# A change to a kernel

A Trainium2 kernel in raw Bass. Each change is traced through the code before it is run; then its result is given, and at the end why.

## The inputs

From the reference program:

~~~python
D_MODEL = 2048
BATCH = 1
SEQ = 512
DEPTH = 1
GRID_W = 64
CTX_LEN = 256
EPS = 1e-6
N_MOD = 6
M_HEADS = 4
M_HEAD_DIM = 256
M_WIDTH = M_HEADS * M_HEAD_DIM
M_CHUNK = 64
M_GATES = 4 * M_HEADS
M_COLS = 4 * M_WIDTH + M_GATES
CV_WIDTH = D_MODEL - M_WIDTH
CV_KSIZE = 31
CV_COLS = 2 * CV_WIDTH
D_MIX = M_WIDTH + CV_WIDTH
N_COLS = M_COLS + CV_COLS
PEER_HEADS = 8
PEER_NKEYS = 128
PEER_EXPERTS = PEER_NKEYS * PEER_NKEYS
PEER_QDIM = 256
PEER_HALF = PEER_QDIM // 2
PEER_TOPK = 16
PEER_BLOCK = 128
kernel_name = 'hybrid_mlstm_conformer_peer_dit'
_drawn_inputs = setup_inputs
def setup_inputs(seed: int = 0) -> dict:
    key = jax.random.key(seed)
    ks = jax.random.split(key, 24)
    D = D_MODEL
    def nrm(k, shape, s):
        return jax.random.normal(k, shape, jnp.float32) * s
    gate_base = jnp.concatenate([jnp.zeros((M_HEADS,), jnp.float32), jnp.linspace(3.0, 6.0, M_HEADS, dtype=jnp.float32),
                                 jnp.zeros((M_HEADS,), jnp.float32), jnp.linspace(3.0, 6.0, M_HEADS, dtype=jnp.float32)])
    return {
        'x': nrm(ks[0], (BATCH, SEQ, D), 1.0),
        'c': nrm(ks[1], (BATCH, D), 1.0),
        'ctx': nrm(ks[2], (BATCH, CTX_LEN, D), 1.0),
        'c_ctx': nrm(ks[3], (D,), 1.0),
        'w_mod': nrm(ks[4], (DEPTH, D, N_MOD * D), 0.5 * D ** -0.5),
        'b_mod': nrm(ks[5], (DEPTH, N_MOD * D), 0.02),
        'g_mix': 1.0 + nrm(ks[6], (DEPTH, D), 0.02),
        'g_ffn': 1.0 + nrm(ks[7], (DEPTH, D), 0.02),
        'w_in': nrm(ks[8], (DEPTH, D, N_COLS), D ** -0.5),
        'b_gate': gate_base + nrm(ks[9], (DEPTH, M_GATES), 0.1),
        'g_mhn': 1.0 + nrm(ks[10], (DEPTH, M_WIDTH), 0.02),
        'conv_w': nrm(ks[11], (DEPTH, CV_KSIZE, CV_WIDTH), CV_KSIZE ** -0.5),
        'conv_b': nrm(ks[12], (DEPTH, CV_WIDTH), 0.02),
        'cn_g': 1.0 + nrm(ks[13], (DEPTH, CV_WIDTH), 0.02),
        'cn_b': nrm(ks[14], (DEPTH, CV_WIDTH), 0.02),
        'w_out': nrm(ks[15], (DEPTH, D_MIX, D), D_MIX ** -0.5),
        'w_query': nrm(ks[16], (DEPTH, D, PEER_HEADS * PEER_QDIM), D ** -0.5),
        'sub_keys': nrm(ks[17], (DEPTH, 2, PEER_NKEYS, PEER_HALF), PEER_HALF ** -0.5),
        'u_emb': nrm(ks[18], (DEPTH, PEER_EXPERTS, D), D ** -0.5),
        'v_emb': nrm(ks[19], (DEPTH, PEER_EXPERTS, D), 1.0),
        'g_final': 1.0 + nrm(ks[20], (D,), 0.02),
    }
def setup_inputs(seed=0):
    import zlib
    import numpy as np
    out = dict(_drawn_inputs(seed))
    spreads = {}
    factors = {'g_mix': 3.34,
     'g_mhn': 67.899,
     'conv_b': 4.159,
     'cn_g': 56.284,
     'cn_b': 60.404,
     'g_final': 23.435,
     'g_ffn': 11.752}
    for name, (base, spread) in spreads.items():
        noise = np.random.default_rng([zlib.crc32(name.encode()), seed]).standard_normal(out[name].shape)
        drawn = base * np.exp(spread * noise) if base else spread * noise
        out[name] = __import__('jax').numpy.asarray(drawn.astype(out[name].dtype))
    for name, factor in factors.items():
        out[name] = (out[name] * factor).astype(out[name].dtype)
    return out
~~~

## The kernel

This version passes the check below. Parts that the changes do not touch are left out, as marked.

~~~python
import concourse.bass as bass
from concourse import mybir
from contextlib import ExitStack
F32 = mybir.dt.float32
F32R = mybir.dt.float32r
BF16 = mybir.dt.bfloat16
U32 = mybir.dt.uint32
ALU = mybir.AluOpType
ACT = mybir.ActivationFunctionType
AX = mybir.AxisListType
P = 128
D = 2048
# ... lines 13 to 17 left out
NB = 512
# ... lines 19 to 30 left out
PH, NK, TOPK = 8, 128, 16
SLOTS = PH * TOPK
# ... lines 33 to 36 left out
CHUNK = 64
JD = LT - 1
TD = JD * P
CHUNKS = TD // CHUNK
GROUP = 4
GROUPS = NK // GROUP
PRE = 44
CHUNK_UNITS = 12
GROUPS_AT = (0, 0, 2, 1, 2, 1, 2, 2, 1, 2, 1, 2)
# ... lines 46 to 58 left out
def hybrid_layer(nc, x, c, ctx_in, c_ctx, w_mod, b_mod, g_mix, g_ffn, w_in, b_gate, g_mhn, conv_w, conv_b,
# ... lines 60 to 67 left out
    neuron_dram = nc.dram_tensor("neurons", [NK, NK, TD], F32)
    x2_dram = nc.dram_tensor("x_after_mixer", [T, D], F32)
    with ExitStack() as ctx:
        def sem(name):
            return ctx.enter_context(nc.semaphore(name))
        def region(name, words, stack=ctx):
            return stack.enter_context(nc.sbuf_tensor(name, [P, words], F32))
        ident = region("ident", P)[:, :]
        mean_w = region("mean_w", P)[:, :]
        iota = region("iota", P)[:, :]
# ... lines 78 to 111 left out
        with ExitStack() as search:
# ... lines 113 to 116 left out
            small = region("small", 2096, search)[:, :]
            region("h2_rows_place", 2048, search)
            tiny = region("tiny", 2873, search)[:, :]
        with ExitStack() as tables:
            region("scores_place", 16384, tables)
            onehot = region("onehot", 3072, tables)[:, :].rearrange("p (g s w n) -> p g s w n", g=2, s=4, w=3)
            expT = region("expT", 2 * TD, tables)[:, :].rearrange("p (w t) -> p w t", w=2)
        with ExitStack() as gather:
            region("h2_hi_dense_place", 6144, gather)
            rows_a = region("rows_a", D, gather)[:, :]
            region("b1_place", 12288, gather)
            region("h2_lo_dense_place", 6144, gather)
            rows_b = region("rows_b", D, gather)[:, :]
            region("split_place", 8192 + 2096, gather)
            rows_c = region("rows_c", D, gather)[:, :]
        with ExitStack() as sweep:
            acc = region("acc", JD * D, sweep)[:, :].rearrange("p (j n) -> p j n", j=JD)
            region("rows_a_place", D, sweep)
            weigh = region("weigh", 4 * GROUP * TD, sweep)[:, :].rearrange("p (s w n) -> p s w n", s=2, w=2)
            a_split = region("a_split", 4 * GROUP * TD, sweep)[:, :]\
                .rearrange("p (s h a t) -> p s h a t", s=2, h=2, t=TD)
# ... lines 138 to 188 left out
        h2_sparse = top[:, 10264:12312]
        rstd_diag = tiny[:, 2240:2752].rearrange("p (i t) -> p i t", i=LT)
        gathered_rows = [rows_a, rows_b, rows_c]
# ... lines 192 to 196 left out
        nval = small[:, 1536:1664]
# ... lines 198 to 203 left out
        pos_a = tiny[:, 480:576].bitcast(U32).rearrange("p (i h k) -> p i h k", i=JD, k=TOPK)
        pos_b = tiny[:, 576:672].bitcast(U32).rearrange("p (i h k) -> p i h k", i=JD, k=TOPK)
        match_b = [tiny[:, 672 + i * NB:672 + (i + 1) * NB].rearrange("p (h a c) -> p h a c", h=2, c=TOPK)
                   for i in range(2)]
        gate = tiny[:, 672:1184].rearrange("p (j h k) -> p j h k", j=LT, k=TOPK)
        gate_s = tiny[:, 1056:1184]
        gate_hi, gate_lo, gate_rest = tiny[:, 672:1056], tiny[:, 1184:1568], tiny[:, 1568:1952]
        neuron_out = tiny[:, 1952:1952 + 2 * TD].rearrange("p (s t) -> p s t", s=2)
        def pair_sums(j, b):
            return B1[:, j * D + b * 4 * NK:j * D + (b + 1) * 4 * NK].rearrange("p (h a c) -> p h a c", h=2, c=TOPK)
        stage = B1[:, 0:8192].rearrange("p (i t) -> p i t", t=CHUNK)
        x2_sparse, y_sparse = rows_a, rows_b
        square_s = weigh[:, 0, :, :].rearrange("p w n -> p (w n)")
        bank = ctx.enter_context(nc.psum_tensor("bank", [P, 8, 512], F32))
        ssq, rms, rstd = stat[:, 0:6], stat[:, 6:12], stat[:, 12:18]
        hssq, hrms, hrstd = stat[:, 18:34], stat[:, 34:50], stat[:, 50:66]
        ssq2, rms2, rstd2 = stat[:, 66:70], stat[:, 70:74], stat[:, 74:78]
        ssq3, rms3, rstd3 = stat[:, 78:82], stat[:, 82:86], stat[:, 86:90]
        consts_made = sem("consts_made")
        c_loaded = sem("c_loaded")
        rows_loaded = sem("rows_loaded")
# ... lines 225 to 316 left out
        hi_made = sem("hi_made")
        split_made = sem("split_made")
        split_used = sem("split_used")
        q_copied = sem("q_copied")
        score_full = sem("score_full")
        score_copied = sem("score_copied")
        h2s_made = sem("h2s_made")
        iota_copied = sem("iota_copied")
        topk = sem("topk")
        idx_made = sem("idx_made")
        gathered = [sem(f"gathered{s}") for s in range(3)]
        rows_used = sem("rows_used")
        soft_in = sem("soft_in")
        soft_exp = sem("soft_exp")
        slots_made = sem("slots_made")
# ... lines 332 to 335 left out
        onehot_used = sem("onehot_used")
        gbank_free = sem("gbank_free")
        table_stored = sem("table_stored")
# ... lines 339 to 359 left out
        def split_hi(act, r):
# ... lines 361 to 364 left out
            nc.scalar.activation(weight_slot(r).bitcast(F32R), ring[:, at, :, :].rearrange("p k n -> p (k n)"),
                                 ACT.Copy).then_inc(whi_made, 1)
# ... lines 367 to 373 left out
        def _(sp):
            def rows(w, q):
# ... lines 376 to 462 left out
            for r in range(U0):
# ... lines 464 to 467 left out
                else:
                    sp.wait_ge(split_made, 2 * (r - 3))
                    sp.dma_start(ring[:, q, :, :], cols(w_query, q, b * NB)).then_inc(quarter_full[q], 16)
# ... lines 471 to 488 left out
            def sweep_loads(i, first=False, last=False):
                for k in range(8):
                    if k == 2 and last:
                        sp.wait_ge(rows_used, 2 * SLOTS)
                        sp.dma_start(x2_sparse, x2_dram[TD:T, :]).then_inc(x2s_loaded, 16)
# ... lines 494 to 500 left out
            sp.wait_ge(table_stored, 16 + 16 * CHUNKS)
            for b in range(2):
                sp.wait_ge(neuron_stored[b], 16 * (NK // 2 - 8))
# ... lines 504 to 507 left out
            for b in range(2):
                sp.wait_ge(neuron_stored[b], 16 * (NK // 2))
# ... lines 510 to 518 left out
            sp.dma_start(out[0, TD:T, :], y_sparse).then_inc(out_stored, 16)
# ... lines 520 to 526 left out
        def _(pool):
# ... lines 528 to 551 left out
            def glu_product(half, c, dst):
                nc.gpsimd.tensor_tensor(out=dst, in0=glu[:, 0, c, :].rearrange("p (r w) -> p r w", w=GRID_W),
                                        in1=glu[:, 1, c, :].rearrange("p (r w) -> p r w", w=GRID_W),
                                        op=ALU.mult).then_inc(glu_used, 1)
# ... lines 556 to 582 left out
            for h in range(HEADS):
                pool.wait_ge(s_copied, 6 * (h + 1))
                for s in range(6):
                    hi = T if s >= LT else (s + 1) * P
                    pool.wait_ge(w_made, 12 * h + 6 + s + 1)
                    nc.gpsimd.tensor_tensor(probT[:, 1, s, 0:hi], probT[:, 1, s, 0:hi], scoreT[:, s, 0:hi],
                                            op=ALU.mult).then_inc(p_back_made, 1)
# ... lines 590 to 629 left out
            for j in range(LT):
                pool.wait_ge(wo_step, 4 * 8)
                pool.dma_start(x2_dram[j * P:(j + 1) * P, :], x2[:, j, :]).then_inc(x2_stored, 16)
            def gather_rows(n):
                if n == 0:
                    pool.wait_ge(split_used, 2 * U0)
                if n == 2:
                    pool.wait_ge(h2s_made, 1)
                if n < SLOTS and n % 32 == 0:
                    pool.wait_ge(idx_made, n // 32 + 1)
                if n >= 3:
                    pool.wait_ge(rows_used, n - 2)
                pool.indirect_dma_start(gathered_rows[n % 3], None, u_rows[:, :] if n < SLOTS else v_emb[0, :, :],
                                        bass.IndirectOffsetOnAxis(row_idx[:, n % SLOTS:n % SLOTS + 1], 0))\
                    .then_inc(gathered[n % 3], 16)
            for r in range(1, V0 + NK):
                rest_half(r, 0)
                rest_half(r, 1)
                if 0 <= r - (U0 + 2) < SLOTS:
                    gather_rows(r - (U0 + 2))
                for m in range(SLOTS):
# ... lines 651 to 653 left out
        def _(act):
            act.dma_start(vec_rows[0:16, :], c[0, :].rearrange("(k p) -> k p", p=P)).then_inc(c_loaded, 16)
            act.dma_start(vec_rows[16:32, :], c_ctx[:].rearrange("(k p) -> k p", p=P)).then_inc(c_loaded, 16)
            act.dma_start(mix_rows[0:32, :], b_mod[0, 0:2 * D].rearrange("(r n) -> r n", n=P)).then_inc(rows_loaded, 16)
# ... lines 658 to 693 left out
            for k in range(KT):
                act.wait_ge(modulated1, 2 * (k + 1))
                nc.scalar.activation(hT_hi[:, k, :].bitcast(F32R), xT[:, k, :], ACT.Copy).then_inc(h_hi, 1)
# ... lines 697 to 710 left out
            act.dma_start(bias_rows, b_mod[0, 2 * D:].rearrange("(r n) -> r n", n=P)).then_inc(rows_loaded, 16)
            act.dma_start(keysT, keys_t[:, :, :]).then_inc(rows_loaded, 16)
            act.dma_start(gate_b, b_gate[0, :].unsqueeze(1)).then_inc(rows_loaded, 16)
            def take_rows(b):
# ... lines 715 to 717 left out
                nc.scalar.activation(row_acc[b % 4], bank[:, 3 + 4 * (b % 2), :], ACT.Copy).then_inc(row_taken, 1)
            def store_rows(g):
                act.wait_ge(row_meaned, g + 1)
                nc.scalar.activation(row_place, bank[:, 2 + 4 * g, :], ACT.Copy, scale=float(CW)).then_inc(mrow_made, 1)
# ... lines 722 to 724 left out
            def copy_row(b, n, buf):
# ... lines 726 to 728 left out
                nc.scalar.activation(buf[:, b % 2, :], bank[:, n, :], ACT.Copy).then_inc(mrow_made, 1)
# ... lines 730 to 735 left out
            def empty_set(j):
# ... lines 737 to 747 left out
                buf = spill_q
                if j < 6:
                    nc.scalar.activation(buf, src, ACT.Copy, scale=HD ** -0.5).then_inc(set_free, 1)
                else:
                    nc.scalar.activation(buf, src, ACT.Sigmoid).then_inc(set_free, 1)
                act.wait_ge(set_free, 2 + j + 1)
                dst = q_dram if j < 6 else o_dram
                act.dma_start(dst[:, 4 * (j % 2):4 * (j % 2) + 4, :], buf).then_inc(spill_stored, 16)
# ... lines 756 to 768 left out
            def empty_kv(n):
# ... lines 770 to 772 left out
                for b in BANK_ORDER:
# ... lines 774 to 780 left out
                    nc.scalar.activation(dst, src, ACT.Copy).then_inc(kv_free, 1)
# ... lines 782 to 787 left out
            def gate_steps(step):
# ... lines 789 to 802 left out
                elif step == 1:
# ... lines 804 to 814 left out
                    nc.scalar.activation(grow[3], grow[2], ACT.Exp, scale=-1.0).then_inc(gate_act, 1)
                    act.wait_ge(gate_act, 2)
                    nc.scalar.activation(grow[4], grow[3], ACT.Ln, bias=one_col[0:64, :]).then_inc(gate_act, 1)
                elif step == 2:
                    act.wait_ge(gate_dve, 5)
                    nc.scalar.activation(grow[1], grow[2], ACT.Exp, scale=-1.0).then_inc(gate_act, 1)
# ... lines 821 to 851 left out
            for h in range(HEADS):
                for s in range(6):
# ... lines 854 to 857 left out
                    nc.scalar.activation(scoreT[:, s, :], bank[:, s % 2, :], ACT.Copy).then_inc(s_copied, 1)
                for d in range(2):
# ... lines 860 to 863 left out
                    for s in range(6):
                        g = g_col[:, s, r:r + 1]
                        if s >= LT:
                            last = nc.scalar.activation(probT[:, d, s, :], bank[:, 2 + d, :], ACT.Exp, bias=g,
                                                        scale=-1.0)
                        else:
                            lo, hi = ((s + 1) * P, T) if d == 0 else (0, s * P)
                            if hi > lo:
                                nc.scalar.activation(probT[:, d, s, lo:hi], bank[:, 2 + d, lo:hi], ACT.Exp, bias=g,
                                                     scale=-1.0)
# ... lines 874 to 892 left out
            nc.scalar.activation(hrms, hssq, ACT.Sqrt, bias=eps_col, scale=1.0 / HD).then_inc(h_rms, 1)
            act.wait_ge(quarter_used, weights_used(WO_R))
            split_hi(act, WO_R + 2)
            for f in range(8):
                act.wait_ge(ht_mixed, f + 1)
                nc.scalar.activation(mix_hi[:, f, :].bitcast(F32R), oT[:, f, :], ACT.Copy).then_inc(ht_hi, 1)
            split_hi(act, WO_R + 3)
            def square2(j, b, step):
# ... lines 901 to 904 left out
                nc.scalar.activation(square2_out, x2[:, j, b * NB:(b + 1) * NB], ACT.Square,
                                     accum_out=hssq[:, 4 * j + b:4 * j + b + 1]).then_inc(x2_squared, 1)
# ... lines 907 to 920 left out
            for j in range(LT):
                square2(j, 3, 24 + 2 * j + 2)
                act.wait_ge(x2_squared, 12 + j + 1)
                nc.scalar.activation(rms2[:, j:j + 1], hssq[:, 4 * j + 3:4 * j + 4], ACT.Sqrt, bias=ssq2[:, j:j + 1],
                                     scale=1.0 / D).then_inc(x2_rms, 1)
            def h2_part(k):
                act.wait_ge(tr2_full, k + 1)
                nc.scalar.activation(h2_hi[:, k, :, :].bitcast(F32R),
                                     bank[:, k % 4, :].rearrange("p (j t) -> p j t", j=LT), ACT.Identity,
                                     bias=h2_shift[:, k:k + 1], scale=h2_scale[:, k:k + 1]).then_inc(tr2_hi, 1)
            def copy_query(b):
                s = 4 - 4 * (b % 2)
                nc.scalar.activation(query[:, b % 2, :, :], bank[:, s:s + 4, :], ACT.Copy).then_inc(q_copied, 1)
            def copy_scores(b):
# ... lines 935 to 937 left out
                s = 4 - 4 * (b % 2)
                for m in range(4):
                    last = nc.scalar.activation(score[:, :, 4 * b + m, :],
                                                bank[:, s + m, :].rearrange("p (j n) -> p j n", j=LT), ACT.Copy)
                last.then_inc(score_copied, 1)
            def copy_h2():
                act.wait_ge(score_copied, 4)
                nc.scalar.activation(bank[:, 0:4, :], h2_sparse.rearrange("p (b n) -> p b n", b=4), ACT.Copy)\
                   .then_inc(h2s_made, 1)
            for k in range(3):
                h2_part(k)
            act.wait_ge(quarter_full[1], landed + 16)
            hi_half(1, 0)
            hi_half(1, 1)
            for r in range(U0):
                for h in range(2):
# ... lines 954 to 964 left out
                    copy_query(r // 4)
                if r % 4 == 1 and r > 4:
                    copy_scores(r // 4 - 1)
            def store_neurons(n, s):
# ... lines 969 to 989 stand in the diff
                if wait:
                    act.wait_ge(neuron_stored[q % 2], unit * 8 + (-8 * (q % 2)))
# ... lines 992 to 1002 stand in the diff
            act.wait_ge(soft_in, 1)
            nc.scalar.activation(gate, gate, ACT.Exp).then_inc(soft_exp, 1)
            for q in range(4):
                neurons(PRE - 4 + q, q)
                if q:
                    act.wait_ge(slotT_full, q)
                    nc.scalar.activation(expT[:, q - 1, :] if q < 3 else gate_rest, bank[:, 6, 0:TD], ACT.Copy)\
                        .then_inc(slotT_made, 1)
# ... lines 1011 to 1023 stand in the diff
            def a_hi(s, group):
                act.wait_ge(weighed, group + 1)
                nc.scalar.activation(a_split[:, s, 0, :, :].bitcast(F32R),
                                     weigh[:, s, 0, :].rearrange("p (a t) -> p a t", t=TD), ACT.Copy)\
                    .then_inc(a_hi_made, 1)
            for k in range(PRE + CHUNKS * CHUNK_UNITS, NK):
                if k == NK - 2:
                    a_hi(0, 0)
                neurons(k, k % 4)
            def sweep_unit(unit, q):
                for h in range(2):
                    next_hi(unit + NK, q, h)
            for k in range(8):
                sweep_unit(k, k % 4)
                if k % 4 == 1:
                    a_hi((k // 4 + 1) % 2, k // 4 + 1)
                if k == 0:
                    store_neurons(NK - 1, 1)
                    for j in range(JD):
                        act.dma_start(x2_dense[:, j, :], x2_dram[j * P:(j + 1) * P, :]).then_inc(last_rows, 16)
                if k == 3:
                    act.wait_ge(rows_used, SLOTS)
                    nc.scalar.activation(nval, nval, ACT.Gelu).then_inc(nval_gelu, 1)
                if k == 6:
                    act.wait_ge(act_made, 1)
                    for b in range(2):
                        act.wait_ge(neuron_stored[b], 16 * (NK // 2))
                    act.dma_start(g_final_row, g_final[:].partition_broadcast(P)).then_inc(last_rows, 16)
                    for i in range(LT):
                        act.dma_start(ga2_part[i], mod_dram[3 * D + i * NB:3 * D + (i + 1) * NB].partition_broadcast(P))\
# ... lines 1054 to 1070 left out
            for o in range(4 * JD):
# ... lines 1072 to 1075 left out
                nc.scalar.activation(square_s[:, D:D + NB], acc[:, j, q * NB:(q + 1) * NB], ACT.Square,
                                     accum_out=hssq[:, 4 * j + q:4 * j + q + 1]).then_inc(y_squared, 1)
                if q == 3:
                    act.wait_ge(y_step, 2)
                    act.wait_ge(y_squared, o + 1)
                    nc.scalar.activation(rms3[:, j:j + 1], hssq[:, 4 * j + 3:4 * j + 4], ACT.Sqrt,
                                         bias=ssq3[:, j:j + 1], scale=1.0 / D).then_inc(x_rms, 1)
        @block.vector
        def _(dve):
            dve.sem_inc(mod_bank_free, 2)
            dve.wait_ge(csig_made, 1)
            nc.vector.tensor_tensor(c_silu, bank[:, 0, 0:32], c_sig, ALU.mult).then_inc(dve_a, 1)
            dve.wait_ge(dve_a, 1)
            nc.vector.tensor_copy(c_rep.rearrange("p k (v r) -> p k v r", v=2),
                                  c_silu.rearrange("p (v k) -> p k v", v=2).unsqueeze(3)
                                  .to_broadcast([P, KT, 2, 16])).then_inc(crep_made, 1)
# ... lines 1092 to 1100 left out
            def normalise(i):
# ... lines 1102 to 1104 left out
                nc.vector.tensor_scalar(x_slot[i], x_slot[i], rstd[:, i:i + 1], None, ALU.mult).then_inc(h_made, 1)
# ... lines 1106 to 1116 left out
            nc.vector.scalar_tensor_tensor(mod_col[:, KT:2 * KT, :], mod_col[:, KT:2 * KT, :], 1.0,
                                           mix_col[:, 32:48].unsqueeze(2).to_broadcast([P, KT, 2]), ALU.add,
                                           ALU.mult).then_inc(dve_a, 1)
# ... lines 1120 to 1125 left out
            for k in range(KT):
                for v, at in enumerate((slice(0, T), slice(T, L))):
                    nc.vector.tensor_scalar(xT[:, k, at], xT[:, k, at], mod_col[:, KT + k, v:v + 1],
                                            mod_col[:, k, v:v + 1], ALU.mult, ALU.add).then_inc(modulated1, 1)
# ... lines 1130 to 1132 left out
            def sum_rows(r):
                b, q = r // 4, r % 4
                rows = bank[:, 3 + 4 * (b % 2), :]
                if q == 0:
                    dve.wait_ge(set_free, b + 3)
                for kk in range(QT):
# ... lines 1139 to 1141 left out
                    if q == 0 and kk == 0:
                        nc.vector.tensor_scalar(rows, ring[:, 3, kk, :], factor, None, ALU.mult).then_inc(row_added, 1)
# ... lines 1144 to 1162 left out
            for pair in range(CTILES // 2):
                dve.wait_ge(glu_done, pair + 1)
                for tap in range(TAPS):
                    for cc in range(2):
# ... lines 1167 to 1175 left out
                        else:
                            dve.wait_ge(conv_step, n - 1)
                            nc.vector.scalar_tensor_tensor(y, u, w, y, ALU.mult, ALU.add).then_inc(conv_step, 1)
# ... lines 1179 to 1199 left out
            nc.vector.tensor_tensor_scan(grow[3], one_col[0:64, :].to_broadcast([64, L]), grow[5], 0.0, ALU.mult,
                                         ALU.add).then_inc(gate_dve, 1)
# ... lines 1202 to 1206 left out
            nc.vector.tensor_tensor(grow[2], grow[3], grow[5], ALU.add).then_inc(gate_dve, 1)
# ... lines 1208 to 1239 left out
            def product(h, s):
# ... lines 1241 to 1243 left out
                nc.vector.tensor_tensor(probT[:, 0, s, lo:T], probT[:, 0, s, lo:T], scoreT[:, s, lo:T],
                                        ALU.mult).then_inc(p_made, 1)
            def head_square(h, j):
# ... lines 1247 to 1250 left out
                nc.vector.tensor_tensor_reduce(out=gate_w, in0=hs, in1=hs, scale=1.0, scalar=0.0,
                                               op0=ALU.mult, op1=ALU.add,
                                               accum_out=hssq[:, 4 * j + h:4 * j + h + 1])\
# ... lines 1254 to 1258 left out
            for h in range(HEADS):
# ... lines 1260 to 1266 left out
                for d in range(2):
                    for j in range(LT):
# ... lines 1269 to 1284 left out
                        if d == 0:
                            nc.vector.tensor_scalar(hs, nb[:, 0:HD], inverse, None, ALU.mult).then_inc(num_free, 1)
# ... lines 1287 to 1308 left out
            nc.vector.tensor_tensor(bias_rows, bias_rows, row_parts[:, 0, :], ALU.add).then_inc(rows_summed, 1)
# ... lines 1310 to 1313 left out
            for f in range(8):
# ... lines 1315 to 1319 left out
                nc.vector.scalar_tensor_tensor(oT[:, f, :], bank[:, 4 + f % 4, :], chan_col[:, 24 + f:25 + f],
                                               oT[:, f, :], ALU.mult, ALU.mult).then_inc(ht_mixed, 1)
# ... lines 1322 to 1329 left out
            def gate_out(b, j):
                nc.vector.tensor_tensor(bank[:, 4 * (b % 2) + j, :], bank[:, 4 * (b % 2) + j, :],
                                        ga1_row[:, b * NB:(b + 1) * NB], ALU.mult).then_inc(wo_step, 1)
            def add_out(b, j):
                part = x2[:, j, b * NB:(b + 1) * NB]
                nc.vector.tensor_tensor(part, part, bank[:, 4 * (b % 2) + j, :], ALU.add).then_inc(wo_step, 1)
# ... lines 1336 to 1352 left out
            nc.vector.tensor_scalar(ssq2, ssq2, 1.0 / D, EPS, ALU.mult, ALU.add).then_inc(a2_made, 1)
# ... lines 1354 to 1372 left out
            for k in range(KT):
                dve.wait_ge(tr2_hi, k + 1)
                part = bank[:, k % 4, :]
# ... lines 1376 to 1380 left out
                if k == 4:
                    nc.vector.scalar_tensor_tensor(h2_sparse, x2[:, LT - 1, :], rstd2[:, LT - 1:LT], sc2_row,
                                                   ALU.mult, ALU.mult).then_inc(a2_made, 1)
                if k == 6:
                    dve.wait_ge(a2_made, 8)
                    nc.vector.tensor_tensor(h2_sparse, h2_sparse, sh2_row, ALU.add).then_inc(h2_made, 1)
            sparse_bank = bank[:, 0:4, :]
            dots_done = [0]
            def dot(n):
                dots_done[0] = n + 1
                dve.wait_ge(gathered[n % 3], 16 * (n // 3 + 1))
                if n == 0:
                    dve.wait_ge(h2s_made, 1)
                rows = gathered_rows[n % 3].rearrange("p (b n) -> p b n", b=4)
                nc.vector.tensor_tensor_reduce(out=rows, in0=sparse_bank, in1=rows, scale=1.0, scalar=0.0,
                                               op0=ALU.mult, op1=ALU.add, accum_out=nval[:, n:n + 1])\
                    .then_inc(rows_used, 1)
            done = [0]
            def put(ins):
                ins.then_inc(topk, 1)
                done[0] += 1
            def top16(jobs):
                start = done[0]
                n = len(jobs)
                for k, (src, val, idx) in enumerate(jobs):
                    put(nc.vector.max(val[:, 0:8], src))
                for k, (src, val, idx) in enumerate(jobs):
                    dve.wait_ge(topk, start + k + 1)
                    put(nc.vector.max_index(idx[:, 0:8], val[:, 0:8], src))
                for k, (src, val, idx) in enumerate(jobs):
# ... lines 1411 to 1456 left out
            def sparse_search(b):
                search([LT - 1], b)
                hh = slice(2 * b, 2 * b + 2)
                nc.vector.scalar_tensor_tensor(row_idx[:, 32 * b:32 * b + 32],
                                               exp1[:, LT - 1, hh, :].rearrange("p h k -> p (h k)"), float(NK),
                                               exp2[:, LT - 1, hh, :].rearrange("p h k -> p (h k)"), ALU.mult,
                                               ALU.add).then_inc(idx_made, 1)
# ... lines 1464 to 1479 left out
            put(nc.vector.tensor_reduce(soft[:, 0:32], gate_g, AX.X, ALU.add))
# ... lines 1481 to 1483 left out
            nc.vector.tensor_tensor(gate_g, gate_g, soft[:, 32:64].unsqueeze(2).to_broadcast([P, LT * PH, TOPK]),
                                    ALU.mult).then_inc(slots_made, 1)
            for n in range(PRE - 7, PRE - 3):
                dot(n)
            dve.wait_ge(slotT_made, 3)
            nc.vector.tensor_copy(gate_hi.bitcast(F32R), gate_rest).then_inc(gate_parts, 1)
# ... lines 1490 to 1514 stand in the diff
                dve.wait_ge(weigh_full[g % 2], 32 * (g // 2 + 1))
                neurons = weigh[:, g % 2, 0, :].rearrange("p (a c t) -> p a c t", a=GROUP, t=CHUNK)
                gates = weigh[:, g % 2, 1, :].rearrange("p (c a t) -> p a c t", a=GROUP, t=CHUNK)
                nc.vector.tensor_tensor(neurons, neurons, gates, ALU.mult).then_inc(weighed, 1)
            def rest_group(g):
                dve.wait_ge(a_hi_made, g + 1)
                nc.vector.tensor_tensor(a_split[:, g % 2, 1, :, :].bitcast(F32R),
                                        weigh[:, g % 2, 0, :].rearrange("p (a t) -> p a t", t=TD),
# ... lines 1523 to 1529 left out
            def flush(unit, j):
                src = full_bank(unit, j)
                part = acc[:, j, (unit % 4) * NB:(unit % 4 + 1) * NB]
                if unit < 4:
                    nc.vector.tensor_copy(part, src).then_inc(sum_free, 1)
                    return
                dve.wait_ge(sum_free, JD * (unit - 4) + j + 1)
                nc.vector.tensor_tensor(part, part, src, ALU.add).then_inc(sum_free, 1)
            def merge(unit, j):
                q = unit % 4
                o = JD * q + j
                part = acc[:, j, q * NB:(q + 1) * NB]
                flush(unit, j)
                dve.wait_ge(sum_free, JD * unit + j + 1)
                nc.vector.tensor_tensor(part, part, ga2_part[q], ALU.mult).then_inc(merge_step, 1)
# ... lines 1545 to 1547 left out
            def finish(j):
# ... lines 1549 to 1551 left out
                for h in range(2):
                    at = slice(h * 1024, (h + 1) * 1024)
                    nc.vector.scalar_tensor_tensor(acc[:, j, at], acc[:, j, at], rstd3[:, j:j + 1], g_final_row[:, at],
                                                   ALU.mult, ALU.mult).then_inc(y_made, 1)
            def add_rows(m):
                n = SLOTS + m
                dve.wait_ge(gathered[n % 3], 16 * (n // 3 + 1))
                rows = gathered_rows[n % 3].rearrange("p (b n) -> p b n", b=4)
                if m == 0:
                    nc.vector.tensor_scalar(sparse_bank, rows, act_s[:, 0:1], None, ALU.mult).then_inc(rows_used, 1)
                    return
                dve.wait_ge(rows_used, n)
                nc.vector.scalar_tensor_tensor(sparse_bank, rows, act_s[:, m:m + 1], sparse_bank, ALU.mult, ALU.add)\
                    .then_inc(rows_used, 1)
            weigh_group(0)
            dot(NK - 5)
            rest_group(0)
            dot(NK - 4)
            rows_added = 0
            for unit in range(NK):
                g = unit // 4
                flush_here = merge if g == GROUPS - 1 else flush
                flush_here(unit, 0)
                if unit % 4 == 0 and g + 1 < GROUPS:
                    weigh_group(g + 1)
                if unit < 3:
                    dot(NK - 3 + unit)
                if unit == 3:
                    dve.wait_ge(nval_gelu, 1)
                    nc.vector.tensor_tensor(act_s, nval, gate_s, ALU.mult).then_inc(act_made, 1)
                    dve.wait_ge(act_made, 1)
                flush_here(unit, 1)
                if unit % 4 == 2 and g + 1 < GROUPS:
                    rest_group(g + 1)
                while rows_added < SLOTS and 3 + rows_added - rows_added // 8 <= unit:
                    add_rows(rows_added)
                    rows_added += 1
                if unit == NK - 11:
                    dve.wait_ge(last_rows, 16 * (JD + 1 + LT))
                    dve.wait_ge(rows_used, 2 * SLOTS)
# ... lines 1592 to 1595 left out
                if unit == NK - 9:
                    dve.wait_ge(s_step, 1)
                    dve.wait_ge(x2s_loaded, 16)
                    nc.vector.tensor_tensor(y_sparse, y_sparse, x2_sparse, ALU.add).then_inc(s_step, 1)
# ... lines 1600 to 1608 left out
                if unit == NK - 2:
                    dve.wait_ge(y_squared, 3 * JD)
                    nc.vector.tensor_reduce(ssq3[:, 0:JD], hssq[:, 0:4 * JD].rearrange("p (j q) -> p j q", q=4)[:, :, 0:3],
                                            AX.X, ALU.add).then_inc(y_step, 1)
# ... lines 1613 to 1618 left out
        def _(pe):
            mm = nc.tensor.matmul
# ... lines 1621 to 1749 left out
            def norm_pass(made, count, src):
                pe.wait_ge(made, count)
# ... lines 1752 to 1903 left out
            def scores(b):
                pe.wait_ge(q_copied, b + 1)
                for m in range(4):
                    for j in range(LT):
                        last = mm(bank[:, 4 - 4 * (b % 2) + m, j * P:(j + 1) * P],
# ... lines 1909 to 1913 left out
                query_unit(r)
                if r % 4 == 1 and r >= 4:
                    scores(r // 4 - 1)
            def gate_group(count, buf):
# ... lines 1918 to 1926 stand in the diff
                    pe.wait_ge(gelu_made, unit + (-1))
                for h in range(2):
                    if h < len(groups):
                        gate_group(*groups[h])
                    pe.wait_ge(split_made, unit * 2 + (2 * U0 + h + 1))
                    for k in range(h * 8, h * 8 + 8):
                        last = mm3(bank[:, 4 + q % 2, 0:TD].rearrange("p (j t) -> p j t", t=P),
                                   [split[:, q % 2, w, k * P:(k + 1) * P] for w in range(2)],
                                   [h2_hi[:, k, 0:JD, :], h2_lo[:, k, 0:JD, :]], k == 0, k == KT - 1)
                    last.then_inc(split_used, 1)
# ... lines 1937 to 1957 left out
            pe.sem_inc(onehot_used, 2)
            with pe.Fori(0, CHUNKS) as chunk:
                group = 0
                for k in range(CHUNK_UNITS):
                    groups = [(chunk * 16 + (g + 1), g % 2) for g in range(group, group + GROUPS_AT[k])]
# ... lines 1963 to 1966 left out
            def sums(unit, k, a_count, first=False):
                pe.wait_ge(a_split_made, a_count)
                s = k // 4 % 2
                for j in range(JD):
                    o = JD * k + j
                    if first and o < 2:
                        pe.wait_ge(gelu_made, NK - 1 + o)
                    elif first and o == 2:
                        pe.wait_ge(gbank_free, 1 + 16 * CHUNKS)
# ... lines 1976 to 2013 left out
~~~

## The check

Each version is built for the chip and then run in the instruction-level simulator with its race detector on. The run must end, and the outputs must be finite and agree with the reference within bounds. A version can fail by a data race, a semaphore race, a deadlock, NaN or inf, wrong values, a read of memory that it has not written, or a refusal by the build. The simulator fills memory that was never written with NaN and refuses most reads of bytes that still belong to an earlier tile.

## Change 1, to the kernel above

~~~diff
--- before.py
+++ after.py
@@ -969,21 +969,14 @@
                 act.wait_ge(gelu_made, n + 1)
                 act.dma_start(neuron_dram[bass.ds(n, 1), :, :].rearrange("a p t -> p (a t)"), neuron_out[:, s, :])\
                    .then_inc(neuron_stored[s], 16)
-            def stage_group(count, at):
-                act.wait_ge(onehot_used, count)
-                nc.scalar.activation(stage[:, :, at:at + 4].rearrange("p i t -> p t i"),
-                                     bank[:, 6, :].rearrange("p (t i) -> p t i", t=4), ACT.Copy)\
-                    .then_inc(gbank_free, 1)
             def next_hi(unit, q, h):
                 if h == 0:
                     act.wait_ge(quarter_full[(q + 2) % 4], unit * 4 + (landed + 16 * (U0 // 4) + 16 - 4 * q
                                                                         + 16 * ((q + 2) // 4)))
                 act.wait_ge(split_used, unit * 2 + (2 * U0 + h + 1))
                 hi_half((q + 2) % 4, h)
-            def neurons(unit, q, groups=(), store=True, wait=True):
+            def neurons(unit, q, store=True, wait=True):
                 for h in range(2):
-                    if h < len(groups):
-                        stage_group(*groups[h])
                     next_hi(unit, q, h)
                 if store:
                     store_neurons(unit + (-1), (q + 1) % 2)
@@ -992,11 +985,11 @@
                 nc.scalar.activation(neuron_out[:, q % 2, :], bank[:, 4 + q % 2, 0:TD], ACT.Gelu)\
                     .then_inc(gelu_made, 1)
             for q in range(4):
-                neurons(q, q, (), q > 0, q > 1)
+                neurons(q, q, q > 0, q > 1)
                 if q == 1:
                     copy_scores(3)
                     copy_h2()
-                    nc.scalar.activation(bank[:, 7, 0:P], iota, ACT.Copy).then_inc(iota_copied, 1)
+                    nc.scalar.activation(bank[:, 4, TD:NB], iota, ACT.Copy).then_inc(iota_copied, 1)
             with act.Fori(1, PRE // 4 - 1) as i:
                 for q in range(4):
                     neurons(i * 4 + q, q)
@@ -1011,13 +1004,8 @@
             act.sem_inc(gbank_free, 1)
             act.sem_inc(table_stored, 16)
             with act.Fori(0, CHUNKS) as chunk:
-                group = 0
                 for k in range(CHUNK_UNITS):
-                    if GROUPS_AT[k] and group == 0:
-                        act.wait_ge(table_stored, chunk * 16 + 16)
-                    groups = [(chunk * 16 + (2 + g + 1), 4 * g) for g in range(group, group + GROUPS_AT[k])]
-                    neurons(chunk * CHUNK_UNITS + (PRE + k), k % 4, groups)
-                    group += GROUPS_AT[k]
+                    neurons(chunk * CHUNK_UNITS + (PRE + k), k % 4)
                 act.wait_ge(gbank_free, chunk * 16 + (1 + 16))
                 act.dma_start(gate_dram[bass.ds(chunk, 1), :, :, :].rearrange("a p i t -> p (a i t)"),
                               stage.rearrange("p i t -> p (i t)")).then_inc(table_stored, 16)
@@ -1490,25 +1478,38 @@
             dve.wait_ge(gate_parts, 1)
             nc.vector.tensor_tensor(gate_lo.bitcast(F32R), gate_rest, gate_hi, ALU.subtract).then_inc(gate_parts, 1)
             dve.wait_ge(gate_parts, 2)
-            iota_bank = bank[:, 7, 0:P]
+            iota_bank = bank[:, 4, TD:NB]
+            gate_parts_at = tiny[:, 672:1696].rearrange("p (h w) -> p h w", h=2)
             def onehots(grp):
                 dve.wait_ge(onehot_used, grp + 1)
                 for s in range(4):
                     tok = slice(4 * grp + s, 4 * grp + s + 1)
-                    nc.vector.tensor_scalar(onehot[:, grp % 2, s, 0, :].bitcast(F32R), iota_bank, expT[:, 0, tok],
+                    nc.vector.tensor_scalar(onehot[:, grp % 2, s, 0, :].bitcast(F32R), iota_bank, expT[:, 1, tok],
                                             None, ALU.is_equal)
-                    for part, gates in enumerate((gate_hi, gate_lo)):
-                        last = nc.vector.tensor_scalar(onehot[:, grp % 2, s, 1 + part, :].bitcast(F32R), iota_bank,
-                                                       expT[:, 1, tok], gates[:, tok], ALU.is_equal, ALU.mult)
+                    last = nc.vector.scalar_tensor_tensor(
+                        onehot[:, grp % 2, s, 1:3, :].bitcast(F32R), iota_bank.unsqueeze(1).to_broadcast([P, 2, P]),
+                        expT[:, 0, tok], gate_parts_at[:, :, tok].to_broadcast([P, 2, P]), ALU.is_equal, ALU.mult)
                 last.then_inc(onehot_made, 1)
+            def stage_group(grp):
+                at = 4 * (grp % 16)
+                dve.wait_ge(onehot_used, grp + 3)
+                if at == 0:
+                    dve.wait_ge(table_stored, 16 * (grp // 16 + 1))
+                parts = bank[:, 6:8, :].rearrange("p b (t h i) -> p (b t) i h", h=2, i=P)
+                nc.vector.tensor_reduce(stage[:, :, at:at + 4].rearrange("p i t -> p t i"), parts, AX.X, ALU.add)\
+                    .then_inc(gbank_free, 1)
             dve.wait_ge(iota_copied, 1)
             dve.wait_ge(score_full, 4)
             group = 0
             for unit in range(PRE, PRE + CHUNKS * CHUNK_UNITS):
                 for _ in range(GROUPS_AT[(unit - PRE) % CHUNK_UNITS]):
                     onehots(group)
+                    if group % 16:
+                        stage_group(group - 1)
                     group += 1
                 dot(unit - 3)
+                if (unit - PRE) % CHUNK_UNITS == CHUNK_UNITS - 1:
+                    stage_group(group - 1)
             for unit in range(PRE + CHUNKS * CHUNK_UNITS, NK - 2):
                 dot(unit - 3)
             def weigh_group(g):
@@ -1918,9 +1919,10 @@
                 pe.wait_ge(onehot_made, count)
                 pe.wait_ge(gbank_free, count)
                 for s in range(4):
-                    for part in range(2):
-                        last = mm(bank[:, 6, s * NK:(s + 1) * NK], onehot[:, buf, s, 1 + part, :].bitcast(F32R),
-                                  onehot[:, buf, s, 0, :].bitcast(F32R), start=part == 0, stop=part == 1)
+                    last = mm(bank[:, 6 + s // 2, (s % 2) * 2 * NK:(s % 2 + 1) * 2 * NK],
+                              onehot[:, buf, s, 0, :].bitcast(F32R),
+                              onehot[:, buf, s, 1:3, :].rearrange("p h n -> p (h n)").bitcast(F32R),
+                              start=True, stop=True)
                 last.then_inc(onehot_used, 1)
             def neurons(unit, q, groups=(), wait=True):
                 if wait:
~~~

### Trace

1. The diff, in order.
- ACT: `stage_group` is removed, and `neurons` loses its `groups` argument (bank 6, `stage`, `onehot_used`, `gbank_free`).
- ACT: the iota copy moves from `bank[:, 7, 0:P]` to `bank[:, 4, TD:NB]`, which is bank 4, columns 384 to 511.
- ACT chunk loop: the `table_stored` wait and the group lists go. The `gbank_free` wait and the DMA of `stage` stay.
- DVE: `iota_bank` moves and `gate_parts_at` is added. The one-hots swap `expT` roles, and the two gated ones become one `scalar_tensor_tensor`.
- DVE: a new `stage_group` reduces banks 6 and 7 into `stage`, and its calls are placed in the unit loop.
- PE: two accumulating matmuls of 128 columns per token become one of 256 columns, spread over banks 6 and 7.

2. Orientation. A matmul gives `lhsT.T @ rhs`. Before, lhsT was the gated one-hot of `expT[:, 1]` and rhs the one-hot of `expT[:, 0]`. Now lhsT is slot 0, made from `expT[:, 1, tok]`, and rhs is slots 1:3, made from `expT[:, 0, tok]` times a gate. Output partitions still carry index 1 and columns index 0. The gate has only moved to the other factor, so hi plus lo gives the same sum.

3. Gate addressing. `gate_parts_at = tiny[:, 672:1696]` with h=2 has rows of 512. Row 0 starts at 672 (`gate_hi`, 672:1056) and row 1 at 1184 (`gate_lo`, 1184:1568). Tokens run from 0 to 383, so both stay inside their parts. Both are written before `dve.wait_ge(gate_parts, 2)`. The new instruction has one PSUM tensor (`iota_bank`) and SBUF for the rest, within the limit of one PSUM tensor input. The shapes are all [P, 2, 128].

4. PSUM layout. Token s goes to bank `6 + s // 2`, columns `(s % 2) * 256` onward: s=0 at bank 6, 0:256; s=1 at 256:512; s=2 and s=3 likewise in bank 7. No matmul crosses a bank. The second `start=True` in a bank clears bits, but no later matmul accumulates on the first output, and data survive. The reduction view `p b (t h i) -> p (b t) i h` has (b t) step 256, i step 1, h step 128. It sums hi and lo for four tokens into [P, 4, 128], matching `stage[:, :, at:at+4]` rearranged. Output is fp32. This closes.

5. Counts for `gbank_free`. ACT adds 1, and DVE adds 1 per group. PE group 0 waits for 1, group 1 for 2 (stage 0), and group 95 for 96 (stage 94). Could ACT's and DVE's increments be confused? DVE's first one follows `onehot_used >= 3`, which needs PE group 0, which itself waited for ACT's 1. They are ordered.

6. Counts for `onehot_used`. PE first adds 2. Group g ends at g+3, and `stage_group(grp)` waits for `grp + 3`: 3 for group 0, 53 for group 50, 98 for group 95. `onehots(grp)` waits for grp+1, so group grp-2 is finished and its buffer is free.

7. Reuse of `stage`. Group 0 waits `table_stored >= 16` (ACT's own increment). Group 16 waits for 32, reached after the DMA of chunk 0. Group 80 waits for 96. ACT issues the DMA of chunk c after `gbank_free >= 16c + 17`, which is stage 16c+15. The removed ACT wait is replaced in full.

8. Is there a cycle? `GROUPS_AT` sums to 16. At k=2 DVE makes groups 0 and 1, then stages 0; at k=3 it makes 2 and stages 1; at k=11 it makes 14 and stages 13, makes 15 and stages 14, runs `dot`, then stages 15. PE group g needs one-hots g and stage g-1, and DVE issues stage g-1 straight after one-hots g. Stage g-1 itself needs only one-hots g-1 and stage g-2. Pool's gather for row n waits `rows_used >= n - 2`, which is dots through n-3. Reaching the split for unit u passes gather u-3 and so needs dots only through u-6, while DVE already did dot u-4. ACT reaches its chunk-end `gbank_free` wait after its own unit work, including the hi halves two units ahead. No cycle shows. The bodies of `rest_half` are left out, and the same allowance rests on their unchanged counts.

9. Later overwriting. Sweep output 0 overwrites bank 4 after `gelu_made`. PE has by then waited for all 96 `onehot_made` counts, so the last iota read is complete. Bank 6 waits `gbank_free >= 97`, and bank 7 follows it in PE program order. These bytes are safe.

10. Who else uses bank 4 while iota lives there? PE's `neurons` writes `bank[:, 4 + q % 2, 0:TD]`, which is bank 4 in every even unit, on all 128 partitions. ACT's GELU reads `bank[:, 4 + q % 2, 0:TD]`. DVE reads `bank[:, 4, TD:NB]` eight times per group of one-hots. The bytes are disjoint: 0:384 against 384:512. `start` clears only written bits of the bank, so iota keeps its values and nothing turns wrong through data alone.

11. Does anything keep those accesses apart in time? Take unit 46 (k=2). PE waits for `gelu_made`, `onehot_made` and `split_made`, then streams matmuls into bank 4. After `onehots(1)` DVE waits only `onehot_used >= 3` for stage 0. Group 0 is issued before the first half of unit 46's neuron matmuls. Once that count comes, DVE stages 0 and runs `dot(43)`. For unit 47 it starts `onehots(2)` with `onehot_used >= 3`, already met. PE may still be in unit 46 writing bank 4. No DVE wait in the loop that makes the one-hots names `split_used` or `gelu_made`. The reverse is free as well: PE waits for group counts, not for DVE to leave bank 4 with the one-hots of a later group.

12. The same test for ACT against DVE: the GELU of unit 46 waits on PE's unit, while DVE may be reading iota for a later group. No semaphore separates the two reads of bank 4.

13. The ACT write of iota: it comes after `neurons(1, ...)` and `copy_h2()`. PE unit 2 targets bank 4 and waits `gelu_made >= 1`, already given by unit 0. So PE may write bank 4, 0:384, while ACT writes columns 384:512. This pair comes earliest and is also unordered.

14. Does disjointness of columns excuse it? The Trainium skill's PSUM page says that any two of TensorE, ScalarE and VectorE on one bank and 32-partition quadrant at once raise `PSUM_COLLISION`, reads against reads and disjoint columns included, and that guarding goes by bank and not by address. Before the change iota had bank 7 to itself, with neurons in 4 and 5 and gates in 6.

15. Weighing. Arithmetic, counts, layout and slot reuse hold. The fault is the shared bank 4: first the ACT iota write against PE's unit 2, then DVE's iota reads against PE's even units and ACT's GELU. The overlap recurs over 72 units; a conflict is very likely if the detector judges by bank. The remaining doubt is whether it judges disjoint columns of one bank as a conflict. The forecast is a PSUM bank conflict.

Verdict before the run: it fails with a data race (chance of passing: 27 in 100).

### Result

The version failed with a data race.

~~~text
PsumBankConflict: PSUM bank conflict (core 0): Activation WRITE(bank) and the earlier PE WRITE(bank) both use PSUM bank 4, partitions 0-31, and nothing orders them: the earlier instruction is PE instruction #5438 and engine Activation is only synchronized with PE instructions through #5398.
Prior Instruction I-16696 :  PE Matmult out=[dt.float32@bank_set+2048:[[4096, 128], [1, 384]]] in=[dt.float32r@h2_hi_set+1664:[[8192, 128], [2048, 3], [1, 128]], dt.float32r@split_set+1664:[[8192, 128], [1, 128]]] start_tensor_calc=False stop_tensor_calc=False tile_size=(128, 128) tile_position=(0, 0) 
Current Instruction I-4087 : ACT Activation out=[dt.float32@bank_set+2432:[[4096, 128], [1, 128]]] in=[dt.float32@iota_set:[[128, 128], [1, 128]], 0, 1, 0] func=ActivationFunctionType.Copy  update:S[iota_copied]++1
~~~

## Trying a fix

Step 13 found this pair. PE's write at bank_set+2048, 384 columns, and ACT's `iota` copy at +2432, 128 columns, share bank 4. Steps 11 and 12 expose DVE's reads likewise. No bank is spare; the one-hots can read `iota` from SBUF, with `iota_copied` kept for order.

~~~diff
--- before.py
+++ after.py
@@ -990,5 +990,5 @@
                     copy_scores(3)
                     copy_h2()
-                    nc.scalar.activation(bank[:, 4, TD:NB], iota, ACT.Copy).then_inc(iota_copied, 1)
+                    act.sem_inc(iota_copied, 1)
             with act.Fori(1, PRE // 4 - 1) as i:
                 for q in range(4):
@@ -1479,5 +1479,5 @@
             nc.vector.tensor_tensor(gate_lo.bitcast(F32R), gate_rest, gate_hi, ALU.subtract).then_inc(gate_parts, 1)
             dve.wait_ge(gate_parts, 2)
-            iota_bank = bank[:, 4, TD:NB]
+            iota_bank = iota
             gate_parts_at = tiny[:, 672:1696].rearrange("p (h w) -> p h w", h=2)
             def onehots(grp):
~~~

Both the write and the later reads of iota leave bank 4, so only PE's neurons and ACT's GELU use it. `iota_copied` still reaches 1, after `copy_h2` has waited for the score copies that emptied bank 7, and it carries ACT's order behind the making of `iota`. The `iota` region stays allocated throughout; a left-out line that reuses it would break this. The new reduction and matmul layout remain untested, but their shapes and counts close, so passing is likely. Chance of passing: 83 in 100.

The patched version passed the check.

The pass confirms that the build, the race detector and the values accept iota read from SBUF; the patched version was not run on a chip. This cures the fault: steps 11 and 12 go with it, and the two edits were tested only together. It gives up iota's PSUM place. "only PE's neurons and ACT's GELU use it" holds only until the sweep overwrites bank 4. ACT's order behind iota's making rested on left-out lines.

## Why change 1 failed

The rule, from the message and the Trainium skill's PSUM page, goes by bank and quadrant, not by address. At the copy, ACT had waited on `split_used` only through unit 1. Before the change, bank 7, used by neither neurons nor gates, protected iota. By that page a chip is harmed too when the accesses overlap: the error is raised and ScalarE's write is mostly dropped (not run).

The trace in hindsight. The forecast was right. Step 13 decided it and names the reported pair; step 14 gives the rule. The result settles the doubt in step 15: disjoint columns of one bank do count as a conflict.

Step 8, "DVE issues stage g-1 straight after one-hots g", is false for g = 16, 32, 48, 64, 80, where stage g-1 is issued before one-hots g, at the chunk end. Step 8, "needs only one-hots g-1 and stage g-2", and step 11, "waits only `onehot_used >= 3` for stage 0", leave out the `table_stored` wait that step 7 gives for the first stage of each chunk; for stage 0 ACT's own increment meets it and orders nothing in bank 4. Step 15, "recurs over 72 units", is too wide: only the 36 even units of those 72 write bank 4.

Step 8's freedom from a cycle and step 9's sweep bank map rested on left-out lines; the patched version's run ended without a deadlock. The DVE reads of iota in steps 11 and 12 are a second fault of the same kind, which no message reported.

To carry over. When a constant is moved into spare columns of a PSUM bank, list every engine that touches any column of that bank in the constant's 32-partition quadrants during the constant's life, its first write included, and find the wait that orders each pair of accesses by two different engines, since disjoint columns do not protect.
